# A change to a kernel

A Trainium2 kernel in raw Bass. Each change is traced through the code before it is run; then its result is given, and at the end why.

## The inputs

From the reference program:

~~~python
D_MODEL = 1024
BATCH = 1
SEQ = 512
DEPTH = 2
N_MIXERS = 2
PLE_DIM = 256
ATT_HEADS = 16
ATT_HEAD_DIM = 64
ATT_WIDTH = ATT_HEADS * ATT_HEAD_DIM
QUERY_BLOCK = 128
REC_HEADS = 8
REC_KEY_DIM = 128
REC_VAL_DIM = 128
REC_WIDTH = REC_HEADS * REC_KEY_DIM
REC_VWIDTH = REC_HEADS * REC_VAL_DIM
CHUNK = 64
N_ATT_LAYERS = (DEPTH + 1) // 2
N_REC_LAYERS = DEPTH // 2
EPS = 1e-6
DEPTH_2 = 1
HEAD_DIM = 64
N_HEADS_A = 8
N_HEADS_B = 8
WIDTH_A = N_HEADS_A * HEAD_DIM
WIDTH_B = N_HEADS_B * HEAD_DIM
ROPE_DIM = HEAD_DIM // 4
ROPE_THETA = 500000.0
IDX_HEADS = 8
IDX_DIM = 64
TOPK_MAX = 256
BLOCK_Q = 128
D_FF = 4 * D_MODEL
IN_SPLITS = (WIDTH_A, WIDTH_A, WIDTH_A,
             WIDTH_B, WIDTH_B, WIDTH_B,
             IDX_HEADS * IDX_DIM, IDX_DIM,
             IDX_HEADS,
             D_MODEL, D_MODEL)
IN_COLS = sum(IN_SPLITS)
_drawn_inputs = setup_inputs
def setup_inputs(seed=0):
    out = dict(first_inputs(seed))
    for name, value in second_inputs(seed + 1).items():
        if name != "x":
            out[name + "_2"] = value
    return out
def setup_inputs(seed=0):
    import zlib
    import numpy as np
    out = dict(_drawn_inputs(seed))
    spreads = {}
    factors = {'b_ada_2': 4.807, 'g_post_mix_2': 3.677, 'g_pre_ffn_2': 3.712, 'g_post_ffn_2': 3.82}
    for name, (base, spread) in spreads.items():
        noise = np.random.default_rng([zlib.crc32(name.encode()), seed]).standard_normal(out[name].shape)
        drawn = base * np.exp(spread * noise) if base else spread * noise
        out[name] = __import__('jax').numpy.asarray(drawn.astype(out[name].dtype))
    for name, factor in factors.items():
        out[name] = (out[name] * factor).astype(out[name].dtype)
    return out
~~~

## The kernel

This version passes the check below. Parts that the changes do not touch are left out, as marked.

~~~python
from contextlib import ExitStack
import numpy as np
import concourse.bass as bass
from concourse import mybir
P = 128
T = 512
TT = T // P
D = 1024
KT = D // P
G = 512
HD = 64
NEG = -3.0e38
# ... lines 13 to 29 left out
FOX_DENSE = [5, 3] + 5 * [3, 2, 3] + 8 * [2]
# ... lines 31 to 40 left out
MID_T = (4, 6, 12, 14)
def out_stages(l, extra):
    return [(f"outa{l}", "DDDD", 2, 0, 0), (f"pt{l}", "DD", 0, 0, 0), *extra, (f"outb{l}", "DDDD", 2, 0, 0),
# ... lines 44 to 50 stand in the diff
    ("tv2", TV, 2, 0, 0), ("qi2", "AAAAAAADDDAA", 2, 4, 0), ("vb2", "AAAAAAA" * 4, 2, 0, 0), ("qka2", "A" * 8, 4, 0, 0),
    ("b2", "A" * 8, 4, 0, 0), ("ga2", "", 4, 0, 0), ("gb2", "", 4, 0, 0), ("merge2", "A" * 16, 4, 16, 8),
# ... lines 53 to 59 stand in the diff
    WHO += _who
# ... lines 61 to 67 stand in the diff
PRODUCTS = [("B11", "A11", 1), ("T1", "S1", 5), ("B22", "S4", 3), ("T3", "S3", 7), ("B21", "A12", 2), ("T2", "S2", 6), ("T4", "A22", 4)]
LAST_OF_K0, LAST_OF_K1 = 2 * 3 + 1, 2 * 4 + 1
def tiles_done(step):
# ... lines 71 to 88 left out
def build(nc, a):
    ctx = ExitStack()
    with ctx:
# ... lines 92 to 100 left out
        feat = {x: slot[x][:, :].rearrange("p (k t) -> p k t", k=KT) for x in "ABCD"}
        tok = {x: slot[x][:, :].rearrange("p (t d) -> p t d", t=TT) for x in "ABCD"}
        xh, xl = sb("xh", [P, KT, T], F32R), sb("xl", [P, KT, T], F32R)
# ... lines 104 to 120 left out
        ev = sb("ev", [P, 4, T])
# ... lines 122 to 137 left out
        stat = sb("stat", [P, 64])
# ... lines 139 to 154 left out
        ada_rows = ada_acc[0]
# ... lines 156 to 169 left out
        t_low = {j: nc.alloc_sbuf_tensor_at(f"t_lo{j}", [P, 2, G], F32R, offset=o) for j, o in t_at.items() if j > 1}
        t_high = {j: nc.alloc_sbuf_tensor_at(f"t_hi{j}", [P, 2, G], F32R, offset=o + 4096) for j, o in t_at.items()}
# ... lines 172 to 198 left out
            return wk[:, 6 + tile, :] if tile < 2 else feat["A"][:, tile - 2, :]
# ... lines 200 to 206 left out
        fox_s = [[ev[:, e, :], ev[:, 2 + e, :], feat["D"][:, 5 + e, :]] for e in range(2)]
        fox_p = feat["D"][:, 0:2, :]
# ... lines 209 to 211 left out
        ps = ctx.enter_context(nc.psum_tensor("banks", [P, 8, 512], F32))
        w_landed = [sem(f"w_landed{s}") for s in range(SLOTS)]
        w_split, w_ready, w_free = sem("w_split"), sem("w_ready"), sem("w_free")
        bank_full, free = sem("bank_full"), {"A": sem("free_act"), "D": sem("free_dve")}
        ev_free, hi_done = sem("ev_free"), sem("hi_done")
        const_in, late_in = sem("const_in"), sem("late_in")
        dve_self, act_self = sem("dve_self"), sem("act_self")
        stored = sem("stored")
        S = {}
        def sg(name):
            if name not in S:
                S[name] = sem(name)
            return S[name]
        def emptied(n):
            return free[WHO[n]], WHO[:n + 1].count(WHO[n])
        def cols(w, c0, n=G, k0=0, kn=4):
# ... lines 228 to 236 left out
        def by_count(c):
            counted[0] += 1
            released[c] = (w_free, counted[0])
        def by_bank(c, n):
            released[c] = (bank_full, n + 1)
# ... lines 242 to 250 left out
        def by_out_and_ple(l):
# ... lines 252 to 256 left out
            by_count(BASE[f"pg{l}"][1] + 2)
            by_bank(BASE[f"pg{l}"][1] + 3, gate_bank(l, 7))
        def by_values(name):
# ... lines 260 to 267 stand in the diff
        by_groups("v1", 1)
        by_groups("fq1", 4)
        by_tiles("g1")
# ... lines 271 to 300 left out
        def _(sp):
            count = [0]
            def slot_of():
                c = count[0]
                if c >= SLOTS:
                    sp.wait_ge(*released[c - SLOTS])
                count[0] += 1
                return c % SLOTS
            def load(src, kn=4):
                s = slot_of()
                sp.dma_start(raw[s][:, 0:kn, :], src).then_inc(w_landed[s], 16)
# ... lines 312 to 315 left out
            def load_beside(w, c0):
                for t in range(4):
                    s = slot_of()
                    sp.dma_start(beside_r[s], cols(w, c0 + t * 256, 256, kn=KT)).then_inc(w_landed[s], 16)
# ... lines 320 to 339 left out
            for adas in (0, 0, 3, 0, 0, 2, 3, 3, 1, 3):
# ... lines 341 to 344 left out
                if count[0] == 3:
                    sp.dma_start(h[:, :, :], a["x"][0].rearrange("(t p) d -> p t d", p=P)).then_inc(sg("x_in"), 16)
# ... lines 347 to 351 left out
            sp.wait_ge(bank_full, BASE["outb0"][0] + 4)
# ... lines 353 to 376 left out
            for i in range(9):
# ... lines 378 to 380 left out
                if 0 < i < 8:
                    for k0 in (4 * i - 4, 4 * i - 2):
                        s = slot_of()
                        sp.dma_start(raw[s][:, :, :].rearrange("p (k n) c -> p k (n c)", k=2), cols(wff2, 0, D, k0=k0, kn=2))\
                          .then_inc(w_landed[s], 16)
                if i == 8:
# ... lines 387 to 396 stand in the diff
                s, kn = c % SLOTS, rows_of_chunk(c)
                if c < 2:
                    for k in range(4):
                        pool.wait_ge(sg("first_hi"), 2 * (4 * c + k) + 2)
                        pool.tensor_tensor(wlo[s][:, k, :], raw[s][:, k, :], wh[s][:, k, :].bitcast(F32), ALU.subtract).then_inc(sg("v_lo"), 1)
                    continue
                if c == BASE["norm3"][1] + 1:
                    for k in range(4):
                        pool.wait_ge(sg("n3_hi"), k + 1)
                        ins = pool.tensor_tensor(wlo[s][:, k, :], raw[s][:, k, :], wh[s][:, k, :].bitcast(F32), ALU.subtract)
                    ins.then_inc(w_ready, 1)
                    continue
# ... lines 409 to 414 stand in the diff
            rounded, c = [BASE["ffn"][1] - 2], BASE["ffn"][1]
            def whole_chunk(c):
                s = c % SLOTS
                rounded[0] += 1
                pool.wait_ge(w_split, rounded[0])
# ... lines 420 to 422 left out
            def low_of_b(s, n, rounds, made):
                pool.wait_ge(w_split, rounded[0] + rounds)
                pool.wait_ge(sg("t_made"), made)
# ... lines 426 to 428 left out
            def low_of_t(j, rounds, dst, made):
                pool.wait_ge(w_split, rounded[0] + rounds)
                pool.wait_ge(sg("t_made"), made)
# ... lines 432 to 451 left out
        def _(pe):
            def wait_bank(n):
                if n >= 8:
                    pe.wait_ge(*emptied(n - 8))
            def bank(n):
                return ps[:, n % 8, :]
            def three(out, s, k, act_h, act_l, ak, m, feature_major, start, stop):
                cut = slice(m * P, m * P + P)
                if feature_major:
                    w_h, w_l, x_h, x_l = wh[s][:, k, cut], wlo[s][:, k, cut], act_h[:, ak, :], act_l[:, ak, :]
                    pe.matmul(out, w_h, x_h, start=start, stop=False)
                    pe.matmul(out, w_h, x_l, start=False, stop=False)
                    return pe.matmul(out, w_l, x_h, start=False, stop=stop)
                w_h, w_l, x_h, x_l = wh[s][:, k, :], wlo[s][:, k, :], act_h[:, ak, cut], act_l[:, ak, cut]
# ... lines 466 to 483 stand in the diff
                        elif m == 3:
# ... lines 485 to 491 stand in the diff
                            pe.wait_ge(w_ready, c + (ch - 1))
                        for m in (2 * half, 2 * half + 1):
                            at_bank = last if last is not None and m == 3 else n + m
                            if ch == 1 and m == 3 and ahead_of_last:
                                ahead_of_last()
                            if ch == 0:
                                wait_bank(at_bank)
                                if tile_ready:
                                    pe.wait_ge(*tile_ready(m))
# ... lines 501 to 506 stand in the diff
                                mm.then_inc(w_free, 1)
            def groups(name, count, kinds, skip=0, **kw):
                n0, c0 = BASE[name][0] + 4 * skip, BASE[name][1] + 2 * skip
                for g in range(count):
                    group(n0 + 4 * g, c0 + 2 * g, kinds, **kw)
            def turn(n, t, src, ready):
                pe.wait_ge(*ready)
# ... lines 514 to 522 left out
            def norm_and_values(name, ready):
                n0, c, _, _ = BASE[name]
# ... lines 525 to 530 left out
                for ch in range(2):
                    for m in range(2):
                        if m == 0:
                            pe.wait_ge(w_ready, c + (ch - 1))
                        if ch == 0:
                            pe.wait_ge(*emptied(n0 + TV_T[m] + 1))
# ... lines 537 to 546 left out
                for m in range(2, 4):
                    pe.wait_ge(*emptied(n0 + TV_T[m] + 1))
# ... lines 549 to 553 left out
            def beside(x, tile, k):
                c = BASE[x][1] + tile // 2
                cut = slice(tile % 2 * P, tile % 2 * P + P)
# ... lines 557 to 565 left out
            def all_banks_free(name):
                for n in range(BASE[name][0] - 8, BASE[name][0]):
                    pe.wait_ge(*emptied(n))
            def attention_scores(x, bias, q_of, k_of, t):
                i, r = divmod(t, 3)
                if t >= 2:
                    pe.wait_ge(sg(x + "_max"), rows_of_steps(t - 2))
                for q, c in ATT_ROWS[r]:
                    kw = (q + 1) * P
                    banks = [ps[:, 2 * (t % 2) + e, c:c + kw] for e in range(2)]
                    for e in range(2):
                        hs = slice(HD * e, HD * e + HD)
                        mm = pe.matmul(banks[e], q_of(i)[hs, q * P:q * P + P], k_of(i)[hs, 0:kw], start=True, stop=not bias)
                        if not bias and (q, c) == ATT_ROWS[r][-1]:
                            mm.then_inc(sg(x + "_scores"), 1)
                    if bias:
                        for e in range(2):
                            hs = slice(HD * e, HD * e + HD)
                            mm = pe.matmul(banks[e], sel_neg[hs, 2 * i + e:2 * i + e + 1].broadcast_to([HD, P]), bias_k[hs, 0:kw],
# ... lines 585 to 591 stand in the diff
                def turns(t):
                    pe.wait_ge(sg(x + "_norm"), rows_of_steps(t))
                    for e in range(2):
                        for c in range(0, ATT_COLS[t % 3], P):
                            mm = pe.transpose(ps[:, 4 + e, c:c + P], probs[e][t % 3][:, c:c + P], ident[:, :])
                    mm.then_inc(sg(x + "_turned"), 1)
                def sums(t):
                    i, r = divmod(t, 3)
                    if r == 0 and i >= 1:
                        pe.wait_ge(sg(x + "_out"), i)
                    pe.wait_ge(sg(x + "_evac"), t + 1)
                    for q, c in ATT_ROWS[r]:
                        for j in range(q + 1):
                            for e in range(2):
                                mm = pe.matmul(ps[HD * e:HD * e + HD, 6, q * P:q * P + P], v_of(j, 2 * i + e),
                                               turned[:, e, c + j * P:c + j * P + P], start=j == 0, stop=j == q)
                    if r == 2:
                        mm.then_inc(sg(x + "_summed"), 1)
                def units(n):
# ... lines 611 to 622 stand in the diff
                    if t + 2 < steps:
                        scores(t + 2)
                    turns(t)
                    if ahead and t == steps - 1:
                        ahead()
                    units(dense[t + 1])
                sums(steps - 1)
# ... lines 630 to 648 left out
            def row_of_roots(ch, m):
                if ch == 0 and m == 0:
                    pe.wait_ge(const_in, 16)
                    pe.wait_ge(*emptied(n0))
# ... lines 653 to 655 left out
            groups("v0", 1, False, between=row_of_roots)
# ... lines 657 to 659 left out
            for k in range(KT):
                if k % 4 == 0:
                    pe.wait_ge(sg("x_lo"), 12 + k)
                pe.matmul(bank(n), wfl_h[:, k, :], xh[:, k, :], start=k == 0, stop=False)
                pe.matmul(bank(n), wfl_h[:, k, :], xl[:, k, :], start=False, stop=False)
                mm = pe.matmul(bank(n), wfl_l[:, k, :], xh[:, k, :], start=False, stop=k == KT - 1)
            mm.then_inc(bank_full, 1)
# ... lines 667 to 674 stand in the diff
                        for q in range(4):
# ... lines 676 to 693 stand in the diff
                       between=last_pair_turned if l else None)
                if l == 0:
                    pe.wait_ge(sg("g0_free"), KT + 1)
# ... lines 697 to 703 left out
                if l == 1:
# ... lines 705 to 707 left out
                    pe.transpose(bank(n)[:, 0:P], small[:, 0:P], ident[:, :]).then_inc(bank_full, 1)
                groups(f"outb{l}", 1, False, act_h=yh, act_l=yl)
                n0, c0, _, _ = BASE[f"mid{l}"]
                pe.wait_ge(*emptied(BASE[f"pt{l}"][0] + 1))
# ... lines 712 to 716 left out
                group_by_halves(BASE[f"pg{l}"][0] + 4, BASE[f"pg{l}"][1] + 2, xh, xl, last=gate_bank(l, 7),
                                ahead_of_last=lambda: first_turns(f"tv{l + 1}", sg(f"tv{l + 1}_xn")))
# ... lines 719 to 749 left out
            for i in range(4):
# ... lines 751 to 786 left out
                for e in range(2):
                    v0 = (2 * i + e) * P
                    pe.wait_ge(sg("kd_copied"), 2 * i + (e + 1))
                    for j in range(TT - 1):
                        cut = slice(j * P, j * P + P)
                        mm = pe.matmul(ps[:, 5 + e, cut], r_kt[e][:, cut], tok["D"][:, j, v0:v0 + P], start=True, stop=True)
                    mm.then_inc(sg("state_add"), 1)
                for e in range(2):
                    v0 = (2 * i + e) * P
                    pe.wait_ge(sg("near_out"), 2 * i + (e + 1))
                    pe.wait_ge(sg("far_kept"), 4 * i + (e + 3))
                    for j in range(TT):
                        cut = slice(j * P, j * P + P)
# ... lines 800 to 812 left out
            n, c, _, _ = BASE["qi2"]
# ... lines 814 to 832 left out
            n, c, _, _ = BASE["vb2"]
# ... lines 834 to 856 left out
            n0, c0 = BASE["b2"][:2]
# ... lines 858 to 887 left out
            def stick_output(t):
# ... lines 889 to 892 left out
                for q, c in STK_ROWS[r]:
                    for j in range(q + 1):
                        for e in range(2):
                            v0 = G + i * P + HD * e
# ... lines 897 to 900 left out
            dense = [0]
# ... lines 902 to 920 left out
            n0, c0, _, _ = BASE["merge2"]
            def banks_of_stick(m):
                return {5: (sg("stk_moved"), STK_STEPS), 6: (sg("stk_out"), 4), 7: (sg("gb2_free"), 9),
                        0: (sg("stk_sigmoids"), 2 * STK_STEPS)}[(n0 + m) % 8]
            for g in range(4):
                group(n0 + 4 * g, c0 + g, True, act_h=yh, act_l=yl, a0=4 * (g % 2), chunks=1, tile_ready=banks_of_stick if g == 0 else None)
# ... lines 927 to 935 stand in the diff
                for k in range(4):
                    pe.matmul(out, wh[s][:, k, w], xh[:, 4 * ch + k, cut], start=ch == 0 and k == 0, stop=False)
                    pe.matmul(out, wh[s][:, k, w], xl[:, 4 * ch + k, cut], start=False, stop=False)
                    mm = pe.matmul(out, wlo[s][:, k, w], xh[:, 4 * ch + k, cut], start=False, stop=ch == 1 and k == 3)
                return mm
            pe.wait_ge(*emptied(turned_rows(1) + 1))
# ... lines 942 to 947 stand in the diff
            pe.wait_ge(*emptied(turned_rows(3) + 1))
            for ch in range(2):
                for m in range(4):
# ... lines 951 to 955 left out
            n, c, _, _ = BASE["ffn"]
# ... lines 957 to 963 left out
            ready = c - 2
            for i in range(1, 9):
                if i < 8:
                    group(n, c, True, lows_done=ready)
                    n, c, ready = n + 4, c + 2, ready + 2
                    pe.wait_ge(ev_free, u0 + 4 * i + 4)
                    for j, (w_name, y_name, _) in enumerate(PRODUCTS):
                        if w_name == "T4":
                            pe.wait_ge(sg("t_made"), 5 * i)
                        else:
                            pe.wait_ge(w_ready, ready + j + 1)
                        (w_h, w_l), (x_h, x_l) = weights(w_name, c), [y_operand(x, y_name) for x in range(2)]
                        for m in range(2):
                            wait_bank(n + 2 * j + m)
                            out, cut = bank(n + 2 * j + m), slice(m * P, m * P + P)
# ... lines 979 to 983 left out
                    n, c, ready = n + 14, c + 2, ready + 6
                else:
                    pe.wait_ge(ev_free, u0 + 4 * i + 4)
# ... lines 987 to 989 left out
        def _(act):
            A = Chain(act, act_self)
            highs = [0]
            def high(c):
# ... lines 994 to 996 left out
                act.wait_ge(w_landed[s], 16 * (c // SLOTS + 1))
                kn = rows_of_chunk(c)
# ... lines 999 to 1001 left out
            def empty(n, dst, func=ACT.Copy, **kw):
                act.wait_ge(bank_full, n + 1)
                act.activation(dst, ps[:, n % 8, :], func, **kw).then_inc(free["A"], 1)
# ... lines 1005 to 1024 left out
            def turned(name, n, t):
                for b in range(2):
                    act.wait_ge(bank_full, n + b + 1)
                    act.activation(xh[:, 4 * b:4 * b + 4, t * P:t * P + P], ps[:, (n + b) % 8, :].rearrange("p (k c) -> p k c", k=4),
                                   ACT.Copy).then_inc(sg(name + "_hi"), 1)
# ... lines 1030 to 1040 left out
            def empty_all(name, count, dst, skip=0, **kw):
                for m in range(count):
                    empty(BASE[name][0] + skip + m, dst(m), **kw)
# ... lines 1044 to 1050 left out
            def out_and_ple(l):
# ... lines 1052 to 1095 left out
                n0, _, u0, _ = BASE[f"pg{l}"]
# ... lines 1097 to 1099 left out
                def square_of_half(m):
                    half, t = divmod(m, 4)
# ... lines 1102 to 1128 left out
            def attention(x, pairs, side, dense, probs, turned, emptied, first_tile_early=False, ahead_of_last=None):
                steps = 3 * pairs
                def exps(t):
                    for e in range(2):
                        for q, c in ATT_ROWS[t % 3]:
                            x_, k = probs[e][t % 3][:, c:c + (q + 1) * P], 2 * q + e
                            exped[0] += 1
                            act.wait_ge(sg(x + "_max"), exped[0])
                            act.activation(x_, x_, ACT.Exp, scale=-1.0, bias=nmax[:, k:k + 1], accum_out=esum[:, k:k + 1])\
                               .then_inc(sg(x + "_exp"), 1)
                def gate_tiles(last):
                    for tile in range(moved[0], last):
                        if ahead_of_last and tile == KT - 1:
                            ahead_of_last()
                        emptied(tile)
                        if tile % 2:
                            high_after(side, tile // 2)
                    moved[0] = max(moved[0], last)
                exped, moved = [0], [0]
                exps(0)
                exps(1)
                for t in range(steps):
                    if t > 0:
                        gate_tiles(tiles_behind(dense, t - 1))
                    act.wait_ge(sg(x + "_turned"), t + 1)
                    w = ATT_COLS[t % 3]
                    act.activation(turned[:, :, 0:w], ps[:, 4:6, 0:w], ACT.Copy).then_inc(sg(x + "_evac"), 1)
                    if t == 0 and first_tile_early:
                        gate_tiles(tiles_behind(dense, 0))
                    if t + 2 < steps:
                        exps(t + 2)
                gate_tiles(KT)
                act.wait_ge(sg(side + "_free"), KT + 1)
            def gate_of_fox(tile):
                g, th = feat["A"][:, tile, :], feat["B"][:, tile, :]
                act.wait_ge(sg("g0_full"), tile + 1)
                act.activation(g, ps[:, 7, :], ACT.Copy, scale=0.5).then_inc(sg("g0_free"), 1)
                act.wait_ge(sg("g0_free"), tile + 2)
# ... lines 1167 to 1170 left out
            for k in range(KT):
                act.wait_ge(sg(f"first_in{k if k < 2 else k // 2 + 1}"), 32 if k % 4 < 2 else 16)
                act.activation(xh[:, k, :], x_cols[:, k, :], ACT.Copy, scale=gain0[:, k:k + 1]).then_inc(sg("first_hi"), 1)
                if k % 4 == 2:
                    act.wait_ge(w_landed[k // 4], 16)
                act.activation(wh[k // 4][:, k % 4, :], raw[k // 4][:, k % 4, :], ACT.Copy).then_inc(sg("first_hi"), 1)
# ... lines 1177 to 1179 left out
            act.sem_inc(sg("c_silu"), 1)
# ... lines 1181 to 1200 left out
            act.wait_ge(*emptied(n))
# ... lines 1202 to 1204 left out
            act.activation(feat["B"][:, 7, :], feat["B"][:, 7, :], ACT.Ln, bias=1.0).then_inc(sg("fl_ln"), 1)
            act.preload_act_table_set("exp_and_others")
            empty_groups("q0", 2, lambda m: feat["A"][:, m, :], scale=HD ** -0.5)
# ... lines 1208 to 1221 stand in the diff
            out_and_ple(0)
            empty_groups("v1", 1, lambda m: tok["D"][:, m, G:D])
            n0, _, u0, _ = BASE["fq1"]
# ... lines 1225 to 1232 left out
            act.dma_start(ev[:, 0, 0:192], a["c_levels"]).then_inc(const_in, 16)
            act.wait_ge(sg("last_sums"), 1)
            act.activation(ada_rows, ps[:, BASE["ada_l"][0] % 8, :], ACT.Copy).then_inc(sg("rows_moved"), 1)
            empty_groups("fq1", 1, lambda m: feat["A"][:, 4 + m, :], skip=12)
            act.sem_inc(sg("g1_free"), 1)
# ... lines 1238 to 1246 left out
            for i in range(4):
# ... lines 1248 to 1256 left out
                for e in range(2):
                    act.wait_ge(sg("kd_turned"), 2 * i + (e + 1))
                    act.activation(r_kt[e], ps[:, 3 + e, 0:384], ACT.Copy).then_inc(sg("kd_copied"), 1)
# ... lines 1260 to 1269 left out
                act.activation(r, r, ACT.Sqrt, bias=eps, scale=1.0 / P).then_inc(sg("o_root"), 1)
# ... lines 1271 to 1312 left out
            n, _, u, _ = BASE["qi2"]
# ... lines 1314 to 1369 left out
            attention("top", 4, "ga2", TOP_DENSE, top_s, top_p, lambda tile: beside(
                "ga2", tile, feat["A"][:, tile, :] if tile < 2 else feat["B"][:, GATE_A[tile], :]), first_tile_early=True,
                ahead_of_last=first_sigmoids)
# ... lines 1373 to 1382 left out
            for t in range(STK_STEPS):
# ... lines 1384 to 1391 left out
                act.activation(stk_turned[:, :, 0:w], ps[:, 4:6, 0:w], ACT.Copy).then_inc(sg("stk_moved"), 1)
# ... lines 1393 to 1402 left out
            n0, _, u0, _ = BASE["merge2"]
# ... lines 1404 to 1430 left out
            def high_by_tiles(k0):
                c = BASE["norm3"][1] + 1
                s = c % SLOTS
                if k0 == 0:
                    act.wait_ge(w_landed[s], 16 * (c // SLOTS + 1))
                for k in (k0, k0 + 1):
                    act.activation(wh[s][:, k, :], raw[s][:, k, :], ACT.Copy).then_inc(sg("n3_hi"), 1)
            act.wait_ge(sg("outa2_eps"), 1)
            for m in range(TT):
                square_of_bank("outb2", out_bank(2, m), stat[:, 4 + m:5 + m])
                root("outb2", stat[:, 12 + m:13 + m], stat[:, 4 + m:5 + m], stat[:, m:m + 1])
# ... lines 1442 to 1450 stand in the diff
            act.sem_inc(w_split, 1)
            highs[0] += 1
            square_of_row(3)
            turned("norm3", turned_rows(2), 2)
# ... lines 1455 to 1457 left out
            n, c, u, _ = BASE["norm3"]
# ... lines 1459 to 1462 left out
            n, c, u, _ = BASE["ffn"]
            def high_of_t(j, made):
                act.wait_ge(sg("t_made"), made)
                act.activation(t_high[j][:, :, :], t_raw[j][:, :, :], ACT.Copy).then_inc(w_split, 1)
            def high_of_first_columns(c):
# ... lines 1468 to 1470 left out
                act.wait_ge(w_landed[s], 16 * (c // SLOTS + 1))
                act.activation(by_k_h[s][:, :, 0, :], by_k_r[s][:, :, 0, :], ACT.Copy).then_inc(w_split, 1)
            def high_of_y(i):
                act.wait_ge(sg("sums_made"), i + 1)
                left, right, sums = y_parts(0)
                act.activation(sums, y_parts(2)[2], ACT.Copy).then_inc(sg("y_hi"), 1)
                act.activation(right, ev[:, 2:4, :], ACT.Copy).then_inc(sg("y_hi"), 1)
                act.activation(left, ev[:, 0:2, 0:2 * P], ACT.Copy).then_inc(sg("y_hi"), 1)
            for i in range(1, 9):
                if i < 8:
# ... lines 1481 to 1484 left out
                        empty_to_ev(n + m, u + m, ACT.Relu)
                    high(c + 3)
                    for j, made in ((3, 2), (2, 3), (4, 4)):
# ... lines 1488 to 1493 stand in the diff
            for m in range(8):
                half, t = divmod(m, 4)
                act.wait_ge(*emptied(n + m))
                square("post3", tok["B"][:, t, half * G:half * G + G], stat[:, 4 * half + t:4 * half + t + 1])
# ... lines 1498 to 1504 left out
        def _(dve):
            V = Chain(dve, dve_self)
            dve.sem_inc(ev_free, 4)
            X = (xh, xl)
            Y = (yh, yl)
            def split_tile(src, s, dst, k):
                dve.tensor_copy(dst[0][:, k, :], src).then_inc(hi_done, 1)
                dve.wait_ge(hi_done, s + 1)
                return dve.tensor_tensor(dst[1][:, k, :], src, dst[0][:, k, :].bitcast(F32), ALU.subtract)
# ... lines 1514 to 1526 left out
            def unit_rows(name, t, g, s=None):
# ... lines 1528 to 1532 left out
                dve.sem_inc(sg(name + "_xn"), 1)
            def gained(t, g, half):
                cut = slice(half * G, half * G + G)
                V.mark(dve.tensor_tensor(tok["D"][:, t, cut], h[:, t, cut], g[:, cut], ALU.mult))
            def whole_rows(name, t, g, s=None):
# ... lines 1538 to 1543 left out
                dve.sem_inc(sg(name + "_xn"), 1)
# ... lines 1545 to 1549 left out
                    dve.tensor_tensor(tok["B"][:, m, 0:G], ps[:, (n + m) % 8, :], grow[:, 0:G], ALU.mult).then_inc(free["D"], 1)
            def gain_of_second_half(l, m):
                n = out_bank(l, m)
                dve.wait_ge(sg(f"outb{l}_squared"), m + 1)
                V.mark(dve.tensor_tensor(tok["B"][:, m, G:D], ps[:, n % 8, :], grow[:, G:D], ALU.mult))
                dve.wait_ge(sg(f"outb{l}_root"), m + 1)
                V.wait()
                dve.reciprocal(stat[:, 12 + m:13 + m], stat[:, 12 + m:13 + m]).then_inc(free["D"], 1)
            def new_rows(l, m):
                dve.wait_ge(*emptied(out_bank(l, m)))
                dve.scalar_tensor_tensor(out=h[:, m, :], in0=tok["B"][:, m, :], scalar=stat[:, 12 + m:13 + m], in1=h[:, m, :],
                                         op0=ALU.mult, op1=ALU.add).then_inc(sg(f"post{l}"), 1)
            def second_half(l, m):
                gain_of_second_half(l, m)
                new_rows(l, m)
            def out_and_ple(l):
# ... lines 1566 to 1569 left out
                    dve.tensor_tensor(p_l[:, k, :], ps[:, (n + k) % 8, :], p_h[:, k, :].bitcast(F32), ALU.subtract).then_inc(free["D"], 1)
# ... lines 1571 to 1574 left out
                n0, _, u0, _ = BASE[f"pg{l}"]
                name = f"tv{l + 1}"
                g, s_ = g_row, s_row if l else None
                def add_gated(m):
                    half, t = divmod(m, 4)
# ... lines 1580 to 1582 left out
                    V.after(dve.tensor_tensor(e, e, tok["A"][:, t, half * G:half * G + G], ALU.mult))
# ... lines 1584 to 1625 left out
            def attention(x, pairs, strip, probs, output, ahead, gate=None, split=None):
# ... lines 1627 to 1721 left out
                dve.sem_inc(sg("fox_bias"), 1)
# ... lines 1723 to 1773 left out
            n0, _, u0, _ = BASE["fq1"]
# ... lines 1775 to 1777 left out
                V.mark(dve.tensor_scalar(feat["B"][:, m, :], e, lbc[:, 0, m:m + 1], lbc[:, 1, m:m + 1], ALU.mult, ALU.add))
                V.after(dve.tensor_scalar(feat["C"][:, m, :], e, lbc[:, 5, m:m + 1], lbc[:, 0, m:m + 1], ALU.mult, ALU.add))
# ... lines 1780 to 1793 left out
            dve.sem_inc(free["D"], 1)
# ... lines 1795 to 1804 left out
                dve.scalar_tensor_tensor(out=feat["B"][:, k, :], in0=ps[:, b, :], scalar=ocol[:, 0:1], in1=gate1(k),
                                         op0=ALU.mult, op1=ALU.mult).then_inc(sg("o_gated"), 1)
            def split_output(k):
                dve.wait_ge(sg("o_gated"), k + 1)
                V.after(dve.tensor_copy(yh[:, k, :], feat["B"][:, k, :]))
                dve.tensor_tensor(yl[:, k, :], feat["B"][:, k, :], yh[:, k, :].bitcast(F32), ALU.subtract).then_inc(sg("rec_split"), 1)
            for i in range(4):
                q_, k_ = [feat["A"][:, 2 * i + e, :] for e in range(2)], [feat["C"][:, 2 * i + e, :] for e in range(2)]
                def decay(e, s):
                    dve.wait_ge(sg("lev_used"), 16 * i + (2 * s + e - 1))
                    if s == 1:
                        dve.tensor_tensor(q_[e], q_[e], feat["B"][:, 2 * i + e, :], ALU.mult).then_inc(sg("lev_qk"), 1)
                        return
                    half = 1 << (s - 2)
# ... lines 1819 to 1873 left out
            n, _, u, _ = BASE["qi2"]
            ki_sin, turned = feat["A"][:, 4, :], ps[:, (n + 9) % 8, :].rearrange("p (t c) -> p t c", t=TT)
# ... lines 1876 to 1879 left out
            dve.sem_inc(free["D"], 3)
# ... lines 1881 to 1894 left out
                rope_tile(n + b, u + m, feat["A"][:, m, :])
# ... lines 1896 to 1963 left out
            for t in range(STK_STEPS):
# ... lines 1965 to 1970 left out
                if t == STK_STEPS - 2:
                    dve.wait_ge(sg("gb2_free"), 3)
                    for j in range(2):
                        dve.tensor_copy(feat["D"][:, 3 + 4 * j, :], ev[:, j, :]).then_inc(sg("gb2_moved"), 1)
            stick_split(3)
            n0, _, u0, s0 = BASE["merge2"]
            for g in range(4):
                for m in range(4):
                    k = 4 * (g // 2) + m
                    dve.wait_ge(*emptied(n0 + 4 * g + m))
# ... lines 1981 to 1984 left out
                    else:
                        V.after(dve.tensor_tensor(e, e, feat["D"][:, GATE_B[k], :], ALU.mult))
                        V.after(dve.tensor_tensor(e, ya, e, ALU.add))
                        split_tile(e, s0 + k, X, k).then_inc(sg("merged"), 1)
                        dve.wait_ge(sg("merged"), k + 1)
                    dve.sem_inc(ev_free, 1)
            first_half(2)
            second_half(2, 0)
            second_half(2, 1)
            dve.wait_ge(sg("rows_in"), 80)
            whole_rows("norm3", 0, g_row3, s_row3)
# ... lines 1996 to 2004 stand in the diff
            lows("norm3", turned_rows(3), 3)
            n = BASE["norm3"][0]
            def squared_relu(n, u):
                for m in range(4):
                    dve.wait_ge(*emptied(n + m))
                    e = ev[:, (u + m) % 4, :]
                    V.mark(dve.tensor_tensor(e, e, e, ALU.mult))
                V.wait()
            def sums_of_y():
# ... lines 2014 to 2020 left out
                dve.sem_inc(sg("sums_made"), 1)
            def lows_of_y(i):
# ... lines 2023 to 2026 left out
                dve.sem_inc(ev_free, 4)
            def landed(c):
                dve.wait_ge(w_landed[c % SLOTS], 16 * (c // SLOTS + 1))
# ... lines 2030 to 2037 stand in the diff
                t1, t2, t3, t4 = (t_raw[j][:, :, :] for j in range(1, 5))
                landed(c)
                t_made(dve.tensor_tensor(t1, b0[:, :, 1, :], b0[:, :, 0, :], ALU.subtract))
                sums_of_y()
                lows_of_y(i - 1)
                landed(c + 1)
# ... lines 2044 to 2059 stand in the diff
                        else:
                            ins = dve.tensor_tensor(x, x, ps[:, b % 8, :], ALU.add)
                        V.mark(ins)
                        dve.wait_ge(dve_self, V.n)
                        dve.sem_inc(free["D"], 1)
# ... lines 2065 to 2079 left out
                dve.wait_ge(bank_full, n + m + 1)
                dve.tensor_tensor(y, y, ps[:, (n + m) % 8, :], ALU.add).then_inc(free["D"], 1)
            dve.wait_ge(sg("gain_row_in"), 64)
# ... lines 2083 to 2099 stand in the diff
    causal[:, 384:] = np.where(i[None, :] > i[:, None], NEG, 0.0)
    s, t = i[:, None] % 32, i[None, :32]
    levels = np.zeros((P, 6, 32), np.float32)
    for l in range(1, 6):
        half = 1 << (l - 1)
# ... lines 2105 to 2157 left out
~~~

## The check

Each version is built for the chip and then run in the instruction-level simulator with its race detector on. The run must end, and the outputs must be finite and agree with the reference within bounds. A version can fail by a data race, a semaphore race, a deadlock, NaN or inf, wrong values, a read of memory that it has not written, or a refusal by the build. The simulator fills memory that was never written with NaN and refuses most reads of bytes that still belong to an earlier tile. The race detector takes semaphore waits and drains, with what follows from them, as order. Queue order serves between TensorE's matmuls and transposes, except in the row-tile case below; on another engine it does not order a compute instruction's write after an earlier compute instruction's read, whatever the distance. It also counts as data races, when nothing orders them, two engines on one PSUM bank and 32-partition quadrant, reads included; two matmuls from different row tiles of one tiling mode into one bank and quadrant; and two Pool instructions in which different Q7 cores both read or both write the same 16 partitions, the cores being counted from each operand's start partition. A wait on an engine's compute instruction covers its earlier compute instructions. Most reads of SBUF or PSUM bytes last written under another tensor's name are refused, padding included.

## Change 1, to the kernel above

~~~diff
--- before.py
+++ after.py
@@ -44,7 +44,7 @@
             (f"mid{l}", MID, 2, 0, 0), (f"pg{l}", "A" * 7, 4, 8, 0)]
 STAGES = [
     ("tv0", "AAAA", 2, 0, 0), ("v0", "AAAA", 2, 0, 0), ("fl0", "A", 0, 0, 0), ("q0", "A" * 8, 4, 0, 0), ("ka0", "AAAA", 2, 0, 0),
-    ("ada_r", "A", 0, 0, 0), ("kb0", "AAAA", 2, 0, 0), ("ada_c", "A", 0, 0, 0), ("g0", "", 4, 0, 0),
+    ("kb0", "AAAAA", 2, 0, 0), ("ada_c", "A", 0, 0, 0), ("g0", "", 4, 0, 0),
     *out_stages(0, []),
     ("tv1", TV, 2, 0, 0), ("v1", "AAAA", 2, 0, 0), ("fq1", "A" * 16, 8, 8, 0), ("ada_l", "D", 0, 0, 0), ("g1", "", 4, 0, 0),
     *out_stages(1, [("modt", "A", 0, 0, 0)]),
@@ -53,7 +53,7 @@
     ("outa2", "DDDD", 2, 0, 0), ("outb2", "DDDDDD", 2, 0, 0), ("norm3", "DDDDDDAAAA", 2, 4, 0),
     ("ffn", ("AAAA" + "D" * 14) * 7 + "D" * 8, 30, 28, 4),
 ]
-OUT2 = (0, 1, 2, 5)
+OUT2 = (0, 1, 2, 7)
 BASE, WHO, _at = {}, "", [0, 0, 0, 0]
 for _name, _who, *_use in STAGES:
     BASE[_name] = tuple(_at)
@@ -61,7 +61,10 @@
     _at = [a + b for a, b in zip(_at, [len(_who), *_use])]
 CHUNKS = _at[1]
 def turned_rows(t):
-    return BASE["outb2"][0] + 3 if t == 0 else BASE["norm3"][0] + 2 * (t - 1)
+    return (BASE["outb2"][0] + 3 + 2 * t) if t < 2 else BASE["norm3"][0] + 2 * (t - 1)
+ADA_ROWS = BASE["kb0"][0] + 2
+def kb0_bank(m):
+    return BASE["kb0"][0] + m + (m >= 2)
 def out_bank(l, m):
     return BASE[f"outb{l}"][0] + (OUT2[m] if l == 2 else m)
 SLOTS = 3
@@ -260,8 +263,10 @@
             by_count(BASE[name][1])
             by_bank(BASE[name][1] + 1, BASE[name][0] + TV_V[3])
         by_group(BASE["tv0"][1], BASE["tv0"][0])
-        for name, count in (("v0", 1), ("q0", 2), ("ka0", 1), ("kb0", 1)):
+        for name, count in (("v0", 1), ("q0", 2), ("ka0", 1)):
             by_groups(name, count)
+        by_count(BASE["kb0"][1])
+        by_bank(BASE["kb0"][1] + 1, kb0_bank(3))
         by_tiles("g0")
         by_out_and_ple(0)
         by_values("tv1")
@@ -387,10 +392,14 @@
                     load(cols(wff2, 0, k0=4 * (i - 1)))
                     load(cols(wff2, G, k0=4 * (i - 1)))
             assert count[0] == CHUNKS, (count[0], CHUNKS)
-            for t in range(TT):
+            for t in range(TT - 1):
                 sp.wait_ge(sg("final"), t + 1)
                 sp.dma_start(a["out"][0][t * P:t * P + P, :], h[:, t, :]).then_inc(stored, 16)
-            sp.wait_ge(stored, 16 * TT)
+            for half in range(2):
+                cut = slice(half * G, half * G + G)
+                sp.wait_ge(sg("final"), TT + half)
+                sp.dma_start(a["out"][0][(TT - 1) * P:T, cut], h[:, TT - 1, cut]).then_inc(stored, 16)
+            sp.wait_ge(stored, 16 * (TT + 1))
         @block.gpsimd
         def _(pool):
             for c in range(BASE["ffn"][1]):
@@ -409,6 +418,9 @@
                 pool.wait_ge(w_split, c - 1)
                 if 2 <= c - BASE["g1"][1] < 5:
                     pool.wait_ge(sg("kd_ready"), 2 * (c - BASE["g1"][1]))
+                for name in ("tv1", "tv2"):
+                    if c == BASE[name][1]:
+                        pool.wait_ge(sg(name + "_xn"), 1)
                 for k in range(kn):
                     ins = pool.tensor_tensor(wlo[s][:, k, :], raw[s][:, k, :], wh[s][:, k, :].bitcast(F32), ALU.subtract)
                 ins.then_inc(w_ready, 1)
@@ -466,18 +478,20 @@
                 pe.matmul(out, x_h, w_h, start=start, stop=False)
                 pe.matmul(out, x_h, w_l, start=False, stop=False)
                 return pe.matmul(out, x_l, w_h, start=False, stop=stop)
-            def group(n, c, feature_major, act_h=xh, act_l=xl, a0=0, chunks=2, kn=4, ready=None, tile_ready=None, between=None, lows_done=None):
+            def group(n, c, feature_major, act_h=xh, act_l=xl, a0=0, chunks=2, kn=4, ready=None, tile_ready=None, between=None, lows_done=None,
+                      bank_of=None):
                 for ch in range(chunks):
                     pe.wait_ge(w_ready, (c - 2 if lows_done is None else lows_done) + ch + 1)
                     for m in range(4):
+                        at_bank = bank_of(m) if bank_of else n + m
                         if ch == 0:
-                            wait_bank(n + m)
+                            wait_bank(at_bank)
                             if tile_ready:
                                 pe.wait_ge(*tile_ready(m))
                         for k in range(kn):
                             if ready and m == 0:
                                 pe.wait_ge(ready[0], ready[1] + 4 * ch + k + 1)
-                            mm = three(bank(n + m), (c + ch) % SLOTS, k, act_h, act_l, a0 + 4 * ch + k, m,
+                            mm = three(bank(at_bank), (c + ch) % SLOTS, k, act_h, act_l, a0 + 4 * ch + k, m,
                                        feature_major, ch == 0 and k == 0, ch == chunks - 1 and k == kn - 1)
                         if ch == chunks - 1:
                             mm.then_inc(bank_full, 1)
@@ -485,7 +499,7 @@
                             mm.then_inc(w_free, 1)
                         if between:
                             between(ch, m)
-            def group_by_halves(n, c, act_h, act_l, tile_ready=None, last=None, ahead_of_last=None):
+            def group_by_halves(n, c, act_h, act_l, tile_ready=None, last=None, ahead_of_last=None, inside_last=None):
                 for half in range(2):
                     for ch in range(2):
                         if half == 0:
@@ -501,6 +515,8 @@
                             for k in range(4):
                                 mm = three(bank(at_bank), (c + ch) % SLOTS, k, act_h, act_l, 4 * ch + k, m, False,
                                            ch == 0 and k == 0, ch == 1 and k == 3)
+                                if (ch, m, k) == (1, 3, 1) and inside_last:
+                                    inside_last()
                             if ch == 1:
                                 mm.then_inc(bank_full, 1)
                             elif half == 1 and m == 3:
@@ -585,7 +601,7 @@
                                            start=False, stop=True)
                             if (q, c) == ATT_ROWS[r][-1]:
                                 mm.then_inc(sg(x + "_scores"), 1)
-            def attention(x, pairs, bias, side, dense, probs, turned, q_of, k_of, v_of, ahead=None, begin=None):
+            def attention(x, pairs, bias, side, dense, probs, turned, q_of, k_of, v_of, begin, ahead=None, first_units=0):
                 steps, unit = 3 * pairs, [0]
                 def scores(t):
                     attention_scores(x, bias, q_of, k_of, t)
@@ -611,12 +627,9 @@
                     for _ in range(n):
                         beside(side, *divmod(unit[0], KT))
                         unit[0] += 1
-                if begin:
-                    begin()
-                else:
-                    scores(0)
-                    scores(1)
-                units(dense[0])
+                units(first_units)
+                begin()
+                units(dense[0] - first_units)
                 for t in range(steps):
                     if t > 0:
                         sums(t - 1)
@@ -667,8 +680,8 @@
             groups("q0", 2, True)
             groups("ka0", 1, True)
             def modulation_rows(ch, m):
-                n = BASE["ada_r"][0]
-                if ch == 0 and m == 3:
+                n = ADA_ROWS
+                if (ch, m) == (1, 1):
                     pe.wait_ge(sg("ada_acc"), 8)
                     wait_bank(n)
                     for g in range(2):
@@ -676,18 +689,22 @@
                             mm = pe.matmul(bank(n)[32 * q:32 * q + 32, :], one_in_32[:, 2 - g:34 - g], ada_acc[4 * g + q],
                                            start=g == 0, stop=g == 1)
                     mm.then_inc(bank_full, 1)
-            groups("kb0", 1, True, between=modulation_rows)
+            group(BASE["kb0"][0], BASE["kb0"][1], True, between=modulation_rows, bank_of=kb0_bank)
             n = BASE["ada_c"][0]
-            pe.wait_ge(*emptied(BASE["ada_r"][0]))
+            pe.wait_ge(*emptied(ADA_ROWS))
             wait_bank(n)
             picks = ident[:, :].rearrange("p (q r) -> p r q", q=4)
             for c in range(4):
                 mm = pe.matmul(bank(n)[:, 8 * c:8 * c + 8], ada_rows[:, c * P:c * P + P], picks[:, 0:2, :], start=True, stop=True)
             mm.then_inc(bank_full, 1)
-            all_banks_free("outa0")
-            pe.wait_ge(sg("fox_bias"), 1)
-            attention("fox", 8, True, "g0", FOX_DENSE, fox_s, fox_p, lambda i: feat["A"][:, i, :], lambda i: feat["B"][:, i, :],
-                      lambda j, hd: tok["C"][:, j, HD * hd:HD * hd + HD])
+            of_fox = (lambda i: feat["A"][:, i, :]), (lambda i: feat["B"][:, i, :])
+            def first_fox_scores():
+                all_banks_free("outa0")
+                pe.wait_ge(sg("fox_bias"), 1)
+                attention_scores("fox", True, *of_fox, 0)
+                attention_scores("fox", True, *of_fox, 1)
+            attention("fox", 8, True, "g0", FOX_DENSE, fox_s, fox_p, *of_fox,
+                      lambda j, hd: tok["C"][:, j, HD * hd:HD * hd + HD], begin=first_fox_scores, first_units=1)
             def out_and_ple(l):
                 groups(f"outa{l}", 1, False, act_h=yh, act_l=yl, ready=(sg("rec_split" if l else "fox_split"), 0),
                        tile_ready=None if l else lambda m: (sg("fox_out"), 8 if m == 3 else 7),
@@ -927,9 +944,9 @@
             groups("outa2", 1, False, ready=(sg("merged"), 0))
             def turn_rows(t):
                 turn(turned_rows(t), t, tok["D"], (sg("norm3_xn"), t + 1))
-            group_by_halves(BASE["outb2"][0], BASE["outb2"][1], xh, xl, last=out_bank(2, 3), ahead_of_last=lambda: turn_rows(0))
+            group_by_halves(BASE["outb2"][0], BASE["outb2"][1], xh, xl, last=out_bank(2, 3), ahead_of_last=lambda: turn_rows(0),
+                            inside_last=lambda: turn_rows(1))
             n0, c, _, _ = BASE["norm3"]
-            turn_rows(1)
             def half_of(half, m, ch):
                 cut, s, w = slice(2 * half * P, 2 * half * P + 2 * P), (c + ch) % SLOTS, slice(m * P, m * P + P)
                 out = bank(n0 + 6 + m)[:, cut]
@@ -942,6 +959,8 @@
             for ch in range(2):
                 pe.wait_ge(w_ready, c + (ch - 1))
                 for m in range(4):
+                    if (ch, m) == (0, 3):
+                        pe.wait_ge(*emptied(out_bank(2, 3)))
                     half_of(0, m, ch)
                     if ch == 1 and m in (0, 2):
                         turn_rows(2 + m // 2)
@@ -1208,14 +1227,16 @@
             act.wait_ge(sg("fox_bias"), 1)
             empty_groups("ka0", 1, lambda m: feat["B"][:, m, :])
             high_after("kb0", 0)
-            empty(BASE["ada_r"][0], ada_rows)
-            empty_all("kb0", 4, lambda m: feat["B"][:, 4 + m, :])
+            for m in range(4):
+                empty(kb0_bank(m), feat["B"][:, 4 + m, :])
+                if m == 1:
+                    empty(ADA_ROWS, ada_rows)
+                    act.sem_inc(sg("g0_free"), 1)
             n = BASE["ada_c"][0]
             act.wait_ge(bank_full, n + 1)
             act.activation(msum.rearrange("p (i c) -> p c i", c=4), ps[:, n % 8, 0:32].rearrange("p (c i) -> p c i", c=4), ACT.Copy)\
                .then_inc(free["A"], 1)
             high_after("kb0", 1)
-            act.sem_inc(sg("g0_free"), 1)
             attention("fox", 8, "g0", FOX_DENSE, fox_s, fox_p, gate_of_fox)
             act.wait_ge(sg("lb_sub"), 1)
             act.activation(lbc[:, 3:5, :], lbc[:, 3:5, :], ACT.Exp).then_inc(sg("lb_exp"), 1)
@@ -1442,9 +1463,10 @@
                 if m == 1:
                     square_of_row(0)
                     square_of_row(1)
-                if m > 1:
-                    turned("norm3", turned_rows(m - 2), m - 2)
-            high_by_tiles(0)
+                if m == 2:
+                    turned("norm3", turned_rows(0), 0)
+                    high_by_tiles(0)
+                    turned("norm3", turned_rows(1), 1)
             square_of_row(2)
             high_by_tiles(2)
             act.wait_ge(sg("n3_hi"), 4)
@@ -1488,6 +1510,10 @@
                         high_of_t(j, 5 * i - 5 + made)
                     for m in range(2, 4):
                         empty_to_ev(n + m, u + m, ACT.Relu)
+                    if i == 7:
+                        for m in range(4):
+                            act.wait_ge(sg("last_squared"), m + 1)
+                            act.activation(xh[:, m, :], ev[:, m, :], ACT.Copy).then_inc(sg("last_hi"), 1)
                     n, c, u = n + 18, c + 4, u + 4
                     high(c)
                     high(c + 1)
@@ -1996,9 +2022,8 @@
             whole_rows("norm3", 1, g_row3, s_row3)
             second_half(2, 2)
             lows("norm3", turned_rows(0), 0)
-            gain_of_second_half(2, 3)
             lows("norm3", turned_rows(1), 1)
-            new_rows(2, 3)
+            second_half(2, 3)
             whole_rows("norm3", 2, g_row3, s_row3)
             whole_rows("norm3", 3, g_row3, s_row3)
             lows("norm3", turned_rows(2), 2)
@@ -2030,8 +2055,14 @@
             def t_made(ins):
                 V.after(ins)
                 dve.sem_inc(sg("t_made"), 1)
+            def last_low_of_t(rounds, made, t4):
+                dve.wait_ge(w_split, rounds)
+                made(dve.tensor_tensor(t_low[4][:, :, :], t4, t_high[4][:, :, :].bitcast(F32), ALU.subtract))
+            def last_low_of_y(m):
+                dve.wait_ge(sg("last_hi"), m + 1)
+                dve.tensor_tensor(xl[:, m, :], ev[:, m, :], xh[:, m, :].bitcast(F32), ALU.subtract).then_inc(ev_free, 1)
             squared_relu(n + 6, BASE["norm3"][2])
-            n, c, u, s = BASE["ffn"]
+            n, c, u, _ = BASE["ffn"]
             for i in range(1, 8):
                 c += 2
                 b0, b1 = by_k_r[c % SLOTS], by_k_r[(c + 1) % SLOTS]
@@ -2044,16 +2075,22 @@
                 t_made(dve.tensor_tensor(t3, b1[:, :, 1, :], b0[:, :, 1, :], ALU.subtract))
                 t_made(dve.tensor_tensor(t2, b1[:, :, 1, :], t1, ALU.subtract))
                 t_made(dve.tensor_tensor(t4, t2, b1[:, :, 0, :], ALU.subtract))
-                squared_relu(n, u)
-                if i == 7:
+                rounds = c + 4 * i
+                if i < 7:
+                    squared_relu(n, u)
+                    last_low_of_t(rounds, t_made, t4)
+                else:
                     for m in range(4):
-                        split_tile(ev[:, m, :], s + m, X, m).then_inc(ev_free, 1)
-                dve.wait_ge(w_split, c + 4 * i)
-                t_made(dve.tensor_tensor(t_low[4][:, :, :], t4, t_high[4][:, :, :].bitcast(F32), ALU.subtract))
+                        dve.wait_ge(*emptied(n + m))
+                        dve.tensor_tensor(ev[:, m, :], ev[:, m, :], ev[:, m, :], ALU.mult).then_inc(sg("last_squared"), 1)
                 n, c, u = n + 4, c + 2, u + 4
                 for j, (_, _, p) in enumerate(PRODUCTS):
                     for m in range(2):
                         b, x = n + 2 * j + m, product_sum(p, m)
+                        if i == 7 and (j, m) == (2, 0):
+                            last_low_of_t(rounds, t_made, t4)
+                        if i == 7 and 5 <= 2 * j + m < 9:
+                            last_low_of_y(2 * j + m - 5)
                         dve.wait_ge(bank_full, b + 1)
                         if i == 1:
                             ins = dve.tensor_copy(x, ps[:, b % 8, :])
@@ -2083,17 +2120,27 @@
             for t in range(TT):
                 dve.wait_ge(*emptied(n + t))
                 V.after(dve.tensor_tensor(tok["D"][:, t, 0:G], tok["B"][:, t, 0:G], grow[:, 0:G], ALU.mult))
-            for t in range(TT):
+            def y_of_second_half(t):
                 m = 4 + t
                 y = tok["B"][:, t, G:D]
                 dve.wait_ge(bank_full, n + m + 1)
                 dve.tensor_tensor(y, y, ps[:, (n + m) % 8, :], ALU.add).then_inc(free["D"], 1)
                 dve.wait_ge(*emptied(n + m))
                 V.mark(dve.tensor_tensor(tok["D"][:, t, G:D], y, grow[:, G:D], ALU.mult))
+            def last_rows(t, c0, c1):
+                dve.scalar_tensor_tensor(out=h[:, t, c0:c1], in0=tok["D"][:, t, c0:c1], scalar=stat[:, 12 + t:13 + t], in1=h[:, t, c0:c1],
+                                         op0=ALU.mult, op1=ALU.add).then_inc(sg("final"), 1)
+            def inverse_of_last_root(t):
                 dve.wait_ge(sg("post3_root"), t + 1)
                 V.after(dve.reciprocal(stat[:, 12 + t:13 + t], stat[:, 12 + t:13 + t]))
-                dve.scalar_tensor_tensor(out=h[:, t, :], in0=tok["D"][:, t, :], scalar=stat[:, 12 + t:13 + t], in1=h[:, t, :],
-                                         op0=ALU.mult, op1=ALU.add).then_inc(sg("final"), 1)
+            for t in range(TT):
+                y_of_second_half(t)
+                if t > 0:
+                    inverse_of_last_root(t - 1)
+                    last_rows(t - 1, 0, D)
+            inverse_of_last_root(3)
+            last_rows(3, 0, G)
+            last_rows(3, G, D)
 def constants():
     i = np.arange(P)
     causal = np.zeros((P, T), np.float32)
~~~

### Trace

**Step 1. Inventory, in diff order.**
- STAGES: `ada_r` disappears, and `kb0` becomes five A banks on two chunks.
- `OUT2` moves row 3 of `outb2` from offset 5 to 7. `turned_rows(1)` moves to `outb2`+5. `ADA_ROWS` and `kb0_bank` are new.
- Release table: `kb0` chunks released by count and by `kb0_bank(3)`.
- SP: the last output tile is stored as two halves, with `final` up to 5 and `stored` up to 80.
- Pool: waits `tv1_xn` and `tv2_xn` before the first chunk of those stages.
- PE: `bank_of`, `inside_last`, `begin` and `first_units`; ada rows at `(1, 1)`; one gate unit before the fox scores; an extra wait in `norm3`.
- ACT: empties `kb0` around `ADA_ROWS`, earlier `g0_free`, reordered norm3 turns, last `xh` copies.
- DVE: `second_half(2, 3)` moved, last split and t4 low interleaved, output tail restructured.

**Step 2. Bank numbering of kb0.** tv0 takes 0-3, v0 4-7, fl0 8, q0 9-16, ka0 17-20. `kb0` is now 21-25: tiles use 21, 22, 24, 25, and `ADA_ROWS` is 23. `ada_c` stays 26 and `outa0` stays 27, so later numbers are unchanged. PE raises `bank_full` for 21, 22, then 23 from `between` at `(1, 1)`, then 24, 25. ACT empties 21, 22, 23, 24, 25 in that order, so `free["A"]` counts agree with `emptied`. Chunks 10 and 11 release by `w_free` and by `bank_full >= 26`. The numbering holds. A left-out line naming `BASE["ada_r"]` would break it; none is printed.

**Step 3. ada rows.** Can ACT overwrite `ada_acc[0]` (which is `ada_rows`) while PE reads it? `empty(ADA_ROWS, ada_rows)` waits `bank_full >= 24`, raised by the last of the eight matmuls. No. The matmuls use K=128 and separate column quadrants, so there are no row-tile conflicts. Open sums in banks 24 and 25 lie in other banks (0 and 1).

**Step 4. Early `g0_free`.** `act.sem_inc(sg("g0_free"), 1)` follows the activation without waiting for it, and a sequencer increment is no completion signal (the Trainium skill's PSUM page). Gate unit 0 writes bank 7, which is 23 % 8. Could PE write while ACT still reads? PE runs `pe.wait_ge(*emptied(ADA_ROWS))` before `ada_c`, and that count comes from the activation itself. Bank 7 is therefore free before unit 0. Unit 0 needs chunk 12; ACT must have made its high half before `exps(0)`, since nothing in `attention` on ACT raises a high until gate tiles come out, so no cycle with scores appears. Waits inside `beside` are left out.

**Step 5. fox scores.** `first_fox_scores` keeps `all_banks_free("outa0")` (banks 19 to 26) and `fox_bias`. Units are 1, then 5−1=4: the total is unchanged. The argument order `*of_fox`, v, `begin=` fits the signature. The top call is left out; with `first_units=0` it behaves as before if its arguments are named.

**Step 6. Pool waits.** Does `tv1_xn` depend on the tv1 chunk that Pool now holds back? Row 0 of tv1 follows from pg0, whose chunks precede it in Pool's order. PE's `first_turns` waits the same semaphore inside the last pg0 group, after those lows exist. No cycle; tv2 is alike with pg1.

**Step 7. outb2 banks.** Let n be `outb2`'s base. PE fills n, n+1, n+2, then turn 0 (n+3, n+4), turn 1 (n+5, n+6) from `(1, 3, 1)`, then row 3 at n+7. DVE frees n, n+1, n+2, the lows at n+3..n+6, then `second_half(2, 3)` at n+7, then n+8..n+11. The orders match the D string. Row 3's first matmul waits `emptied(n-1)`, outa2's last bank, which DVE frees without needing outb2.

**Step 8. Turn 1 inside an open group.** Transposes go to banks n+5 and n+6 while n+7 accumulates, so its written bits are untouched. ACT's `turned(..., 1)` writes `xh` columns 128-255 while PE may still read columns 384-511 for m=3; DVE's lows write `xl` likewise. The readers of columns 128-255 ended with row 1, before `bank_full` reached n+6. Disjoint bytes.

**Step 9. norm3 banks.** `half_of` writes n+12..n+15, physically n+4..n+7. The first three are covered by `emptied(turned_rows(1) + 1)`, which is n+6. The fourth is row 3's bank, and `if (ch, m) == (0, 3)` waits `emptied(out_bank(2, 3))`. That free comes after `outb2_squared` and `V.wait()`, so ACT's and DVE's reads are over.

**Step 10. Cycle around rows 1-3.** PE's turn 1 needs `norm3_xn` 2; DVE reaches it after rows 0 and 1, which ACT squares at m == 1. ACT at m == 2 needs n+2, turn 0, and the landed chunk norm3+1. That slot's previous chunk is outb2's first, counted free in half 1 of ch 0, before `ahead_of_last`. Nothing printed makes that load wait on row 3. ACT then takes turn 1, then squares row 3, and DVE follows. No cycle.

**Step 11. Last hidden tiles.** ACT at i == 7 empties m=2,3, having waited all four banks, then copies squared `ev` to `xh[:, 0:4]`. PE's last wff1 group is therefore over, and `xh` and `xl` are free. DVE squares after `emptied(n + m)`, raises `last_squared`, later waits `last_hi` and writes `xl`. The four `last_low_of_y` at indices 5-8 raise `ev_free` by 4, replacing the four of `split_tile`, so the i == 8 wait still counts right and also covers `xh` transitively. `u` is 48 plus multiples of 4, so `ev[:, m, :]` names the right tile.

**Step 12. t4 low at index 4.** Does PE need it sooner? Only T4, j=6, waits `t_made` 35; DVE passes indices 0-3 on B11 and T1. ACT's `high_of_t(4)` needs 34, already made, and precedes ACT's new waits. `rounds` is taken before `c` moves, so it has the old value. The `made` values in Pool's lows are left out; those for B11 and T1 would have to demand the fifth increment to stall, which nothing printed shows.

**Step 13. Output tail.** `final` is raised 1, 2, 3, then 4 and 5 for halves of row 3; SP waits exactly these. `V.after(dve.reciprocal(...))` also waits for the marked `tok["D"]` product before `last_rows` reads it. `y_of_second_half(t)` precedes the wait on `post3_root` t, so ACT is never starved. The first store reads columns 0-511 while DVE writes 512-1023. `stored` reaches 16·5.

**Step 14. Weighing.** No fault is found in the printed lines. The riskiest new access is `norm3`'s fourth bank on top of row 3's, closed by the wait on `emptied(out_bank(2, 3))`; next is gate unit 0 in bank 7, closed by `emptied(ADA_ROWS)`. The forecast is a pass, with left-out uses of moved names and slots as the remaining risk.

Verdict before the run: it passes the check (chance of passing: 83 in 100).

### Result

The version passed the check. It also gave the right result on a Trainium2 chip.

## Why change 1 passed

A near version failed with a data race:

~~~text
PsumBankConflict: PSUM bank conflict (core 0): PE WRITE(banks) and the earlier Activation READ(banks) both use PSUM bank 0, partitions 0-31, and nothing orders them: the earlier instruction is Activation instruction #779 and engine PE is only synchronized with Activation instructions through #778.
Prior Instruction I-11178 : ACT Activation wait:S[norm3_squared]>=2 out=[dt.float32@slots_set+11264:[[16384, 128], [1, 512]], dt.float32@stat_set+7:[[64, 128], [1, 1]]] in=[dt.float32@banks_set:[[4096, 128], [1, 512]], 0, 0.03125, 0] func=ActivationFunctionType.Square  update:S[outb2_squared]++1
[cut]
~~~

From that version to this one:

~~~diff
--- before.py
+++ after.py
@@ -960,4 +960,6 @@
                 pe.wait_ge(w_ready, c + (ch - 1))
                 for m in range(4):
+                    if (ch, m) == (0, 3):
+                        pe.wait_ge(*emptied(out_bank(2, 3)))
                     half_of(0, m, ch)
                     if ch == 1 and m in (0, 2):
~~~

The likeliest break is the reuse of row 3's bank. `OUT2` now puts that row at `outb2`+7. With `norm3` starting at `outb2`+6, `half_of(0, 3, ch)` writes `outb2`+15, the same physical bank modulo 8. The older wait `emptied(turned_rows(1) + 1)` reaches only `outb2`+6. `if (ch, m) == (0, 3):` adds a wait on `emptied(out_bank(2, 3))`, whose increment sits on the reciprocal in `gain_of_second_half`. DVE issues that after waiting for `outb2_squared` and, through `V.wait()`, for its own read of the bank.

The near version lacks only that wait. Its message names a PE write against an earlier Activation Square reading bank 0 into column 7 of `stat`, with `outb2_squared` incremented: `square_of_bank("outb2", out_bank(2, m), stat[:, 4 + m:5 + m])` at m = 3. PE was ordered only through Activation #778, and the read is #779. The message does not name the matmul; the added line makes it likely the m = 3 one.

The check states the rule: two engines on one bank and quadrant need order. The Trainium skill's PSUM page says such an overlap raises an error on the chip and gives wrong data; no run of the near version there is shown.

The trace in hindsight. The forecast was right. Step 9 decided it: it found `outb2`+12 to +15 lying on `outb2`+4 to +7 and closed the fourth by the new wait, exactly the line the near version lacks. Steps 4, 6, 10 and 12 leaned partly on left-out lines: the waits in `beside`, how row 0 of `tv1` follows from pg0, the loads, and the `made` values in Pool's lows. Step 13 took `V.after` to wait for earlier marks, though `Chain` is not printed. The passing runs, in the simulator and on the chip, settle the doubts about a stall or about a remaining use of `BASE["ada_r"]`, since the kernel built and ended.

To carry over. When a change moves a PSUM result to another bank of a rotating set, recompute which later write lands on that bank modulo 8. Check that this write waits for the moved result's last reader on every engine, since a wait on the neighbouring bank's release may stop one instruction short.
